# A change to a kernel

A Trainium2 kernel in raw Bass. Each change is traced through the code before it is run; then its result is given, and at the end why.

## The inputs

From the reference program:

~~~python
D_MODEL = 1024
BATCH = 1
SEQ = 512
DEPTH = 2
N_META = 16
MIX_WIDTH = D_MODEL
DIFF_WIDTH = MIX_WIDTH // 2
FOX_WIDTH = MIX_WIDTH - DIFF_WIDTH
DIFF_QK_DIM = 64
DIFF_V_DIM = 2 * DIFF_QK_DIM
DIFF_HEADS = DIFF_WIDTH // DIFF_V_DIM
FOX_HEAD_DIM = 64
FOX_HEADS = FOX_WIDTH // FOX_HEAD_DIM
ROPE_THETA = 10000.0
Q_BLOCK = 128
NORM_EPS = 1e-6
SPLITS = (DIFF_HEADS * 2 * DIFF_QK_DIM, DIFF_HEADS * 2 * DIFF_QK_DIM, DIFF_WIDTH, DIFF_WIDTH,
          FOX_WIDTH, FOX_WIDTH, FOX_WIDTH, FOX_WIDTH, FOX_HEADS)
PROJ_WIDTH = sum(SPLITS)
GRID_W = 64
CTX_LEN = 256
N_MIXERS = 4
ROPE_BASE = 10000.0
NEG_INF = -1e30
NA_HEADS = 16
NA_HEAD_DIM = D_MODEL // NA_HEADS
NA_WIN_ROWS = 8
NA_WIN_COLS = 16
RW_HEAD = 64
RW_HEADS = D_MODEL // RW_HEAD
RW_DECAY_LORA = 64
RW_ICLR_LORA = 64
RW_GATE_LORA = 128
RW_GN_EPS = 64e-5
MLA_HEADS = 16
MLA_Q_RANK = 384
MLA_KV_RANK = 256
MLA_NOPE = 64
MLA_ROPE = 32
MLA_V = 64
SWA_Q_HEADS = 16
SWA_KV_HEADS = 4
SWA_HEAD_DIM = 64
def setup_inputs(seed=0):
    out = dict(first_inputs(seed))
    for name, value in second_inputs(seed + 1).items():
        if name != "x":
            out[name + "_2"] = value
    return out
def setup_inputs(seed=0):
    import zlib
    import numpy as np
    out = dict(_drawn_inputs(seed))
    spreads = {}
    factors = {'subln_g': 5.066,
     'na_q_g_2': 8.0,
     'na_k_g_2': 8.0,
     'na_rpb_2': 5.027,
     'rw_w1_2': 6.646,
     'rw_w2_2': 6.873,
     'rw_ln_g_2': 3.751,
     'rw_ln_b_2': 21.844}
    for name, (base, spread) in spreads.items():
        noise = np.random.default_rng([zlib.crc32(name.encode()), seed]).standard_normal(out[name].shape)
        drawn = base * np.exp(spread * noise) if base else spread * noise
        out[name] = jnp.asarray(drawn.astype(out[name].dtype))
    for name, factor in factors.items():
        out[name] = (out[name] * factor).astype(out[name].dtype)
    return out
~~~

## The kernel

This version passes the check below. Parts that the changes do not touch are left out, as marked.

~~~python
from contextlib import ExitStack, contextmanager
import math
import numpy as np
import concourse.bass as bass
import concourse.mybir as mybir
F32 = mybir.dt.float32
ALU = mybir.AluOpType
ACT = mybir.ActivationFunctionType
AX = mybir.AxisListType
P = 128
BANK = 512
BANKS = 8
D = 1024
KD = D // P
SEQ = 512
LT = SEQ // P
# ... lines 17 to 19 left out
DEPTH = 2
EPS = 1e-6
HEAD = 64
CHUNK = 512
SLOTS = 3
# ... lines 25 to 30 left out
def bank(k, b, n=BANK, first=0):
    return k.psum[:, b * BANK + first:b * BANK + first + n]
@contextmanager
def stage(k, names):
    k.stage_no += 1
    sems = {n: k.nc.alloc_semaphore(f"{n}_{k.stage_no}") for n in names.split()}
    with k.nc.Block() as block:
        yield block, Named(sems)
    k.nc.clear_and_free_semaphores(list(sems.values()))
    k.nc.all_engine_barrier()
class Chain:
    def __init__(self, eng, sem, base=0):
        self.eng, self.sem, self.base, self.n = eng, sem, base, 0
    def __call__(self, ins):
        self.n += 1
        ins.then_inc(self.sem, 1)
        self.eng.wait_ge(self.sem, self.base + self.n)
def load_chunk(k, sp, c):
    slot = c % SLOTS
    for place, src in k.chunks[c]:
        sp.dma_start(place(k.ring[:, slot]), src).then_inc(k.chunk_loaded[slot], 16)
def feed(k, sp, c0, product, ends):
    for n, end in enumerate(ends):
        if c0 + n + SLOTS < len(k.chunks):
            sp.wait_ge(product, end)
            load_chunk(k, sp, c0 + n + SLOTS)
def chunk_here(k, pe, c):
    total = 16 * sum(len(k.chunks[x]) for x in range(c % SLOTS, c + 1, SLOTS))
    pe.wait_ge(k.chunk_loaded[c % SLOTS], total)
    return k.ring[:, c % SLOTS]
def columns(w, n):
    src = w[:, n * CHUNK:(n + 1) * CHUNK].rearrange("(a p) n -> p a n", p=P)
    return [(lambda slot: slot, src)]
def turn_count(segs):
    return len(segs) * KD
def turn_tensor(k, pe, s, src, segs, strided=False):
    j = 0
    block = lambda rows, t, a: src[0:rows, t, a * P:(a + 1) * P]
    if strided:
        block = lambda rows, t, a: src[0:rows, t, :].rearrange("r (f a) -> r a f", a=KD)[:, a, :]
    for tiles, rows, _ in segs:
# ... lines 72 to 81 left out
def turn_out(k, eng, s, dst, segs, scale, shift, mine, grid=False):
    j = 0
    for g, (tiles, rows, col) in enumerate(segs):
# ... lines 85 to 99 left out
def turn(k, src, dst, segs, scale=None, shift=None):
    with stage(k, "turned act_turned dve_turned") as (block, s):
        @block.tensor
        def _(pe):
            turn_tensor(k, pe, s, src, segs)
        @block.scalar
        def _(act):
            turn_out(k, act, s, dst, segs, scale, shift, 0)
        @block.vector
        def _(dve):
            turn_out(k, dve, s, dst, segs, scale, shift, 1)
def norm_turn(k, src, xn, dst, segs, scale, shift=None, strided=False, grid=False):
    nc = k.nc
    tiles = [(t, rows) for ts, rows, _ in segs for t in ts]
    with ExitStack() as mem, stage(k, "cleared summed rooted inverted normed turned act_turned dve_turned") as (block, s):
        junk = mem.enter_context(nc.sbuf_tensor(f"junk{k.stage_no}", [P, D], F32))
        stat = mem.enter_context(nc.sbuf_tensor(f"stat{k.stage_no}", [P, 3, 8], F32))
        @block.gpsimd
        def _(pool):
            nc.gpsimd.memset(stat[:, 0, :], 1.0).then_inc(s.cleared, 1)
# ... lines 120 to 131 left out
        def _(dve):
            dve.wait_ge(s.rooted, 1)
            nc.vector.reciprocal(stat[:, 2, :], stat[:, 1, :]).then_inc(s.inverted, 1)
            dve.wait_ge(s.inverted, 1)
            for n, (t, rows) in enumerate(tiles):
                nc.vector.tensor_scalar(xn[0:rows, t, :], src[0:rows, t, :], stat[0:rows, 2, n:n + 1], None,
                                        ALU.mult).then_inc(s.normed, 1)
            turn_out(k, dve, s, dst, segs, scale, shift, 1, grid)
        @block.tensor
        def _(pe):
            pe.wait_ge(s.normed, len(tiles))
            turn_tensor(k, pe, s, xn, segs, strided)
TOK = SEQ + NMETA
HSEGS = [(list(range(LT)), P, 0), ([LT], NMETA, SEQ)]
# ... lines 146 to 193 stand in the diff
                        last = nc.tensor.matmul(bank(k, b), uT[:, a, t * P:(t + 1) * P], w[:, a, :], **st)
                    else:
                        for q in range(META_PARTS):
# ... lines 197 to 235 stand in the diff
    lam_init = 0.8 - 0.6 * math.exp(-0.3 * l)
    with ExitStack() as mem, stage(k, "mirrored rotated act_step dve_step summed gated lam_exp") as (block, s):
        room = spare[:, :, :].rearrange("p a b -> p (a b)")
# ... lines 239 to 242 left out
        def _(sp):
            sp.wait_ge(s.summed, 2)
            sp.dma_start(k.decay_rows[l], ncum[:, :]).then_inc(k.decay_stored, 16)
            sp.wait_ge(k.decay_stored, 16 * (l + 1))
            sp.dma_start(nb, k.decay_rows[l].partition_broadcast(P)).then_inc(k.decay_here, 16)
        @block.tensor
        def _(pe):
            for j in range(8):
                if j >= 4:
                    pe.wait_ge(s.rotated, j - 3)
                nc.tensor.matmul(bank(k, 2 * (j % 4)), k.rope_mirror[:, :], qkT[:, j, 0:SEQ], start=True, stop=True)
                nc.tensor.matmul(bank(k, 2 * (j % 4) + 1, NMETA), k.rope_mirror[:, :], qkT[:, j, SEQ:TOK],
                                 start=True, stop=True).then_inc(s.mirrored, 1)
        @block.scalar
        def _(act):
            act.wait_ge(s.dve_step, 2)
            nc.scalar.activation(lam[:, 2:4], lam[:, 0:2], ACT.Exp).then_inc(s.lam_exp, 1)
            chain = Chain(act, s.act_step)
            chain(nc.scalar.activation(work[:, 0, :], zf[:, :], ACT.Abs))
            chain(nc.scalar.activation(work[:, 1, :], work[:, 0, :], ACT.Exp, scale=-1.0))
            chain(nc.scalar.activation(work[:, 0, :], work[:, 1, :], ACT.Ln, bias=1.0))
            for t, rows in HTILES:
                nc.scalar.activation(Z[0:rows, t, :], Z[0:rows, t, :], ACT.Silu).then_inc(s.gated, 1)
# ... lines 266 to 292 left out
    pairs = []
# ... lines 294 to 300 left out
    pairs = hybrid_pairs()
# ... lines 302 to 309 left out
        sb = lambda n, shape: mem.enter_context(nc.sbuf_tensor(f"{n}{k.stage_no}", shape, F32))
# ... lines 311 to 336 left out
            def _(sp):
                copy_bias(k, sp)
# ... lines 339 to 568 left out
        sb = lambda n, shape: mem.enter_context(nc.sbuf_tensor(f"{n}{k.stage_no}", shape, F32))
# ... lines 570 to 572 left out
        def _(pool):
            nc.gpsimd.memset(stat[:, 0, :], 1.0).then_inc(s.cleared, 1)
# ... lines 575 to 593 left out
        def _(act):
            act.wait_ge(s.summed, len(tiles))
            nc.scalar.activation(stat[:, 1, :], stat[:, 0, :], ACT.Sqrt, bias=EPS, scale=1.0 / P).then_inc(s.rooted, 1)
def add_projection(k, srcT, tiles, X, gate=None, held=()):
    nc = k.nc
    c0 = k.c
    jobs = [(n, t, rows) for n in range(2) for t, rows in tiles]
# ... lines 601 to 604 left out
        def _(sp):
            for c in held:
                if c < len(k.chunks):
                    load_chunk(k, sp, c)
            feed(k, sp, c0, s.product, [len(tiles) * (n + 1) for n in range(2)])
# ... lines 610 to 632 left out
def hybrid_layer(k, l):
    nc = k.nc
    last = l == DEPTH - 1
    with ExitStack() as mem:
        sb = lambda n, shape: mem.enter_context(nc.sbuf_tensor(f"h{l}_{n}", shape, F32))
        uT = sb("uT", [P, KD, TOK])
        O = sb("O", [P, 5, D])
        norm_turn(k, k.X, O, uT, HSEGS, lambda g, a: k.norm_cols[:, l, a:a + 1])
        with ExitStack() as inner:
            sbi = lambda n, shape: inner.enter_context(nc.sbuf_tensor(f"h{l}_{n}", shape, F32))
            qkT = sbi("qkT", [P, 16, TOK])
            V = sbi("V", [P, 5, D])
            Z = sbi("Z", [P, 5, D])
# ... lines 646 to 652 stand in the diff
            hybrid_attend(k, l, qkT, V, Z, O, lam, nb, free, not last)
            tiles = HTILES[:LT] if last else HTILES
# ... lines 655 to 658 left out
        add_projection(k, uT, tiles, k.X, held=[k.c + 2])
def second_start(k, tiles, norm):
    nc = k.nc
    with ExitStack() as mem, stage(k, "here scaled summed rooted step gain_here") as (block, s):
        sb = lambda n, shape: mem.enter_context(nc.sbuf_tensor(f"{n}{k.stage_no}", shape, F32))
        junk, stat, gain = sb("junk", [P, D]), sb("stat", [P, 3, LT]), sb("gain", [P, D])
        @block.sync
        def _(sp):
# ... lines 667 to 672 stand in the diff
        @block.scalar
        def _(act):
            if not norm:
                return
            for t in range(LT):
                if t:
                    act.wait_ge(s.summed, t)
                nc.scalar.activation(junk[:, :], k.X[:, t, :], ACT.Square,
                                     accum_out=stat[:, 0, t:t + 1]).then_inc(s.summed, 1)
            act.wait_ge(s.summed, LT)
            nc.scalar.activation(stat[:, 1, :], stat[:, 0, :], ACT.Sqrt, bias=EPS, scale=1.0 / D).then_inc(s.rooted, 1)
        @block.vector
        def _(dve):
# ... lines 686 to 693 left out
            dve.wait_ge(s.here, 16 * (len(tiles) + CT))
            nc.vector.tensor_scalar(k.na_q_cols[:, :], k.na_q_cols[:, :], HEAD ** -0.5, None, ALU.mult).then_inc(s.scaled, 1)
# ... lines 696 to 770 stand in the diff
REL_ROWS, REL_COLS = 2 * WIN_ROWS - 1, 2 * WIN_COLS - 1
GRID_ROWS = SEQ // GRID
# ... lines 773 to 775 left out
TABLE = GRID * REL_ROWS
SHIFTS = (WIN_COLS - 1) * REL_ROWS + GRID_ROWS - 1
COPY = TABLE + SHIFTS + 8
# ... lines 779 to 782 left out
NA_PAIRS = NA_HEADS // 2
def copy_bias(k, sp):
    for h in range(NA_HEADS):
        src = bass.AP(tensor=k.d["na_table"].tensor, offset=h * TABLE, ap=[[0, WIN_COLS], [0, GRID_ROWS], [1, TABLE]])
        dst = bass.AP(tensor=k.bias_rows.tensor, offset=h * P * COPY,
                      ap=[[GRID_ROWS * COPY + REL_ROWS, WIN_COLS], [COPY + 1, GRID_ROWS], [1, TABLE]])
# ... lines 789 to 797 left out
        at = v * (WIN_COLS // 2)
        last = k.nc.gpsimd.tensor_tensor(bias(h)[:, v, :].rearrange("p (x r) -> p x r", r=GRID_ROWS), table[:, at:at + STRIP, 0:GRID_ROWS],
                                         k.na_mask[:, v, :].unsqueeze(2).to_broadcast([P, STRIP, GRID_ROWS]), ALU.add)
# ... lines 801 to 803 left out
    c0 = k.c
    n_tiles = LT + CT
    heads = CHUNK // HEAD
    jobs = [(n, t) for n in range(6) for t in range(n_tiles)]
    N, NV = len(jobs), 2 * n_tiles
    FIRST_BANKS = 4
    half = KD // 2
# ... lines 811 to 819 left out
        sb = lambda n, shape: mem.enter_context(nc.sbuf_tensor(f"{n}{k.stage_no}", shape, F32))
# ... lines 821 to 839 left out
        def _(pool):
            pool.wait_ge(s.product, n_tiles * 5)
            nc.gpsimd.memset(zeros, 0.0).then_inc(s.cleared, 1)
            for h in range(2):
                shade_bias(k, pool, h, raw, bias)
# ... lines 845 to 927 left out
def neighbour_attend(k, qT, kT, V, V_between, oT, room, prob, probT):
    nc = k.nc
    tiles = LT + CT
    units = [(p, t) for p in range(NA_PAIRS) for t in range(tiles)]
    N = len(units)
    raw, bias, zeros = room
    with ExitStack() as mem, stage(k, "scored peaked exped inverted normed flipped copied valued stored") as (block, s):
# ... lines 935 to 953 left out
        def _(sp):
            for h in range(2, NA_HEADS):
                load_bias(k, sp, h, raw)
        @block.gpsimd
        def _(pool):
            for h in range(2, NA_HEADS):
                if h >= 4:
                    pool.wait_ge(s.peaked, last_latent(h // 2 - 2))
                shade_bias(k, pool, h, raw, bias)
# ... lines 963 to 1049 left out
        def _(act):
# ... lines 1051 to 1056 left out
            def copy(x):
                if x >= 2:
                    act.wait_ge(s.valued, x - 1)
                for m in range(2):
                    act.wait_ge(s.flipped, 2 * x + m + 1)
                    nc.scalar.activation(probT[:, x % 2, m, 0:extent(x)], bank(k, 4 + m, extent(x)), ACT.Copy).then_inc(s.copied, 1)
            for x in range(N + 2):
                if x < N:
# ... lines 1065 to 1079 stand in the diff
        slot = lambda n: k.ring[:, (k.c + n) % SLOTS].rearrange("p a b -> p (a b)")
        shades, probs = slot(7), slot(8)
# ... lines 1082 to 1089 left out
        room = (raw, bias, zeros)
# ... lines 1091 to 1093 left out
        wide = lambda at: probs[:, at:at + pair].rearrange("p (m e) -> p m e", m=2)
# ... lines 1095 to 1098 left out
EXPERTS = 16
CAP_L, CAP_C = 2 * SEQ // EXPERTS, 2 * CTX // EXPERTS
ROUND = 4
HALF_K = KD // 2
# ... lines 1103 to 1106 left out
    rows = "(p a) n -> p a n" if j < 4 else "(a p) n -> p a n"
# ... lines 1108 to 1116 left out
        sb = lambda n, shape: mem.enter_context(nc.sbuf_tensor(f"{n}{k.stage_no}", shape, F32))
        stat = sb("stat", [P, 2, 8])
        affT, left, rank = sb("affT", [EXPERTS, TOK2]), sb("left", [EXPERTS, TOK2]), sb("rank", [EXPERTS, TOK2])
        ones = sb("ones", [EXPERTS, SEQ])
# ... lines 1121 to 1123 left out
        def _(sp):
            for t, _ in tiles:
                sp.dma_start(k.rows[t * P:(t + 1) * P, :], xn[:, t, :]).then_inc(k.rows_stored, 16)
            for t, _ in tiles:
                sp.dma_start(sums[t * P:(t + 1) * P, :], k.X[:, t, :]).then_inc(k.sums_stored, 16)
# ... lines 1129 to 1145 left out
        def _(act):
            act.wait_ge(s.step, 4)
            nc.scalar.activation(raw[:, :, :], raw[:, :, :], ACT.Exp).then_inc(s.exped, 1)
# ... lines 1149 to 1181 left out
def experts(k, l, aff, slot, sums, room_a, room_b, with_ctx):
    nc = k.nc
    c0 = k.c
# ... lines 1185 to 1195 left out
    wide = lambda r: slice(r.at * streams[0].width, r.at * streams[0].width + r.width)
# ... lines 1197 to 1203 left out
    onehot, at = carve(flat_a, 0, 2, nt, P)
    pair, at = carve(flat_a, at, 2, nt, 2)
    gate, at = carve(flat_a, at, ROUND, 4)
    xinT, at = carve(flat_a, at, 2, KD, M)
    hidT, at = carve(flat_a, at, KD, M)
    assert at <= (LT + CT) * D
    xg, at = carve(flat_b, 0, 2, D)
    y, at = carve(flat_b, at, 2, D)
    hid, at = carve(flat_b, at, W)
    silu, at = carve(flat_b, at, W)
    labels, at = carve(flat_b, at, 2 * P + LT + CT)
# ... lines 1215 to 1218 left out
    with ExitStack() as mem, stage(k, "labels_here labelled onehot placed listed begun even_here odd_here xin_flipped xin_ready up silued hid_ready flipped "
                                      "hid_copied down y_ready scattered weighted reloaded") as (block, s):
        index = mem.enter_context(nc.sbuf_tensor(f"index{k.stage_no}", [P, ROUND], mybir.dt.int32))
# ... lines 1222 to 1351 left out
        def _(dve):
# ... lines 1353 to 1360 left out
            def list_tokens(x):
                for r in streams:
                    rows = slice(r.first, r.first + r.n)
                    nc.vector.tensor_copy(index[rows, x:x + 1], bank(k, 7, 1, INDEX_AT + 2 * r.at)[rows, :])
                nc.vector.tensor_copy(gate[:, x, 0:2 * NS], bank(k, 7, 2 * NS, INDEX_AT)).then_inc(s.listed, 1)
# ... lines 1366 to 1372 stand in the diff
                        last = nc.vector.tensor_tensor(rows(h, r), got, col(GAIN, h, r), ALU.mult)
                last.then_inc(s.weighted, 1)
                dve.wait_ge(s.weighted, part + 1)
# ... lines 1376 to 1380 left out
            for b in range(2):
                nc.vector.tensor_copy(pair[:, b, :, 0:1], token_id.unsqueeze(2)).then_inc(s.labelled, 1)
# ... lines 1383 to 1390 left out
            with dve.Fori(0, EXPERTS // ROUND) as it:
                for x in range(ROUND):
# ... lines 1393 to 1405 left out
                    for r in streams:
                        for q in range(r.parts):
                            mine, cols = slice(q * r.n, (q + 1) * r.n), slice(q * r.width, (q + 1) * r.width)
# ... lines 1409 to 1413 left out
def expert_layer(k, l, with_ctx):
    nc = k.nc
    A, B, C, E = k.big
    feat = lambda buf: buf[:, :, :].rearrange("p a b -> p (a b)").rearrange("p (a b) -> p a b", a=KD)
# ... lines 1418 to 1424 stand in the diff
        route(k, l, feat(B), A, sums, aff, slot, tiles)
        experts(k, l, aff, slot, sums, C, E, with_ctx)
CH = 64
PAIRS = 8
# ... lines 1429 to 1444 left out
    halves = lambda name: [columns(d[name][0], n) for n in range(2)]
    return [lora1] + halves("rw_w_r_2") + halves("rw_w_v_2") + halves("rw_w_k_2") + [lora2, [], []] + halves("rw_w_o_2")
def rwkv_project(k, hT, xx, bufs, tw, ta, tg, R, V, K):
    nc = k.nc
    c0 = k.c
# ... lines 1450 to 1452 left out
    jobs = [(0, 0, 0, t) for t in tokens] + [(1, 0, 2 * CH, t) for t in tokens] + [(2, 0, 4 * CH, tokens[0])]
# ... lines 1454 to 1456 left out
    end = [max(j for j, x in enumerate(jobs) if x[0] == m) + 1 for m in range(6)]
    chunk_end = [max(j for j, x in enumerate(jobs) if x[1] == c) + 1 for c in range(7)]
# ... lines 1459 to 1465 stand in the diff
                h, x = hT[:, :, first:first + n], xx[:, :, first:first + n]
# ... lines 1467 to 1488 left out
        def _(act):
            out(k, act, s, jobs, range(len(jobs)), 0, tw, ta, tg, R, V, K)
# ... lines 1491 to 1509 left out
        m, c, at, moving = jobs[j]
# ... lines 1511 to 1513 left out
        done = (s.act_out, s.dve_out)[mine]
        got = bank(k, j % BANKS)
# ... lines 1516 to 1527 left out
        dst = {0: tw, 1: ta, 2: tg}.get(m)
        dst = dst[:, first:first + n] if dst is not None else (R if m == 3 else K)[:, f, first:first + n]
# ... lines 1530 to 1542 left out
        def _(sp):
            sp.dma_start(head_spread, k.d["head_spread"]).then_inc(s.table_here, 16)
            sp.dma_start(k.x_saved, k.X[:, 0:LT, :]).then_inc(s.saved, 16)
            sp.wait_ge(s.saved, 16)
# ... lines 1547 to 1619 left out
    pairs = lambda t, z: own(t, z).rearrange("p (a x) -> p a x", a=PAIRS)
# ... lines 1621 to 1707 left out
                def after(who, z, it, name):
                    wait(ev[who][z].sem, ev[who][z].value(it, name))
# ... lines 1710 to 1830 left out
                def after(who, z, it, name):
                    act.wait_ge(ev[who][z].sem, ev[who][z].value(it, name))
# ... lines 1833 to 1900 left out
                def after(who, z, it, name):
                    dve.wait_ge(ev[who][z].sem, ev[who][z].value(it, name))
# ... lines 1903 to 2045 left out
        def _(pool):
            nc.gpsimd.tensor_tensor(v3, v3, over(bonus[:, :, :].rearrange("p c a -> p (c a)")), ALU.mult).then_inc(s.bonused, 1)
# ... lines 2048 to 2099 left out
        def _(sp):
            for c in range(k.c, k.c + 3):
                if c + SLOTS < len(k.chunks):
                    load_chunk(k, sp, c + SLOTS)
    k.c += 3
def rwkv_layer(k):
    nc = k.nc
# ... lines 2107 to 2113 stand in the diff
        twc, tac = sb("twc", [P, CH]), sb("tac", [P, CH])
        d_end = sb("d_end", [P, DIRS * PAIRS])
# ... lines 2116 to 2118 left out
        V = flat(C).rearrange("p (c a i) -> p c a i", c=TOK2 // CH, a=PAIRS)
        rwkv_project(k, feat(A), feat(E), (feat(B), feat(C)), tw, ta, tg, R, V, feat(E))
        K, KK = feat(E), feat(A)
# ... lines 2122 to 2125 left out
        room = [left[:, 0:D], left[:, D:2 * D], k.gates[:, 1, :], k.gates[:, 3, :]]
# ... lines 2127 to 2130 left out
        room = flat(A)
# ... lines 2132 to 2137 left out
def weight_chunks(d, layers):
    chunks = []
    for l in range(DEPTH):
        if f"hybrid{l}" in layers:
# ... lines 2142 to 2151 stand in the diff
            chunks += rwkv_chunks(d)
        if f"moe{l}" in layers:
            chunks += [[(half_rows, expert_chunk(d, l, e, j))] for e in range(EXPERTS) for j in range(W_CHUNKS)]
    return chunks
# ... lines 2156 to 2164 stand in the diff
    "a0_cols": [P, DIRS * PAIRS], "running": [P, DIRS, 2 * CH], "before_m": [P, DIRS, CH],
    "upto_m": [P, DIRS, CH], "eye2": [P, CH], "head_ones": [P, P],
# ... lines 2167 to 2172 left out
def resident(k, mem, shapes):
    tiles = {n: mem.enter_context(k.nc.sbuf_tensor(f"{n}_sb", s, F32)) for n, s in shapes.items()}
    k.update(tiles)
    return tiles
def load_resident(k, sp, tiles, here):
    total = 0
    for name, t in tiles.items():
        src = k.d[name]
        if name == "lam_vec":
            src = src.partition_broadcast(P)
        sp.dma_start(t[:], src).then_inc(here, 16)
        total += 16
    return total
def build(nc, d, out, layers):
    k = Named(nc=nc, d=d, stage_no=0, c=0)
    k.chunks = weight_chunks(d, layers)
# ... lines 2189 to 2194 stand in the diff
    k.sums = nc.dram_tensor("sums", [TOK2, D], F32).ap()
    k.out = out[0]
    k.rows_stored, k.sums_stored, k.n_stored = nc.alloc_semaphore("rows_stored"), nc.alloc_semaphore("sums_stored"), 0
    k.x_saved = nc.dram_tensor("x_saved", [P, LT, D], F32).ap()
    with ExitStack() as mem:
        k.psum = mem.enter_context(nc.psum_tensor("psum", [P, BANKS * BANK], F32))
        k.ring = mem.enter_context(nc.sbuf_tensor("ring", [P, SLOTS, KD, CHUNK], F32))
# ... lines 2202 to 2210 stand in the diff
                    for t in range(LT):
                        sp.dma_start(k.X[:, t, :], d["x"][0, t * P:(t + 1) * P, :]).then_inc(s.here, 16)
                    sp.dma_start(k.X[0:NMETA, LT, :], d["meta_tokens"]).then_inc(s.here, 16)
# ... lines 2214 to 2219 stand in the diff
                    for l in range(DEPTH):
                        init = 0.8 - 0.6 * math.exp(-0.3 * l)
                        nc.vector.tensor_scalar(k.subln_cols[:, l, :], k.subln_cols[:, l, :], 1.0 - init, None,
                                                ALU.mult).then_inc(s.scaled, 1)
# ... lines 2224 to 2226 left out
        with ExitStack() as second:
            sb = lambda n, shape: second.enter_context(nc.sbuf_tensor(n, shape, F32))
# ... lines 2229 to 2240 stand in the diff
                    rwkv_layer(k)
# ... lines 2242 to 2248 left out
        def _(sp):
            for t in range(LT):
                sp.dma_start(k.out[t * P:(t + 1) * P, :], k.X[:, t, :]).then_inc(s.stored, 16)
            sp.wait_ge(s.stored, 16 * LT)
def host_arrays(inputs):
# ... lines 2254 to 2256 left out
    half = HEAD // 2
# ... lines 2258 to 2270 left out
    cols = lambda v: np.ascontiguousarray(np.moveaxis(v.reshape(v.shape[:-1] + (-1, P)), -1, 0))
# ... lines 2272 to 2275 left out
    a["w_forget"] = np.ascontiguousarray(a["w_in"][:, :, 4096:].reshape(DEPTH, KD, P, FOX_HEADS).transpose(2, 0, 1, 3))
# ... lines 2277 to 2283 stand in the diff
    inside = (c[None, :] >= start) & (c[None, :] < start + WIN_COLS)
# ... lines 2285 to 2325 left out
~~~

## The check

Each version is built for the chip and then run in the instruction-level simulator with its race detector on. The run must end, and the outputs must be finite and agree with the reference within bounds. A version can fail by a data race, a semaphore race, a deadlock, NaN or inf, wrong values, a read of memory that it has not written, or a refusal by the build. The simulator fills memory that was never written with NaN and refuses most reads of bytes that still belong to an earlier tile.

## Change 1, to the kernel above

~~~diff
--- before.py
+++ after.py
@@ -146,48 +146,142 @@
 HTILES = [(t, P) for t in range(LT)] + [(LT, NMETA)]
 DIFF_HEADS = 4
 FOX_HEADS = 8
-def hybrid_project(k, l, uT, qkT, V, Z, zf):
+def mod_schedule():
+    wide = [j for j in range(FEATURE_JOBS)] + [FEATURE_JOBS + j for j in range(4 * len(HTILES)) if HTILES[j % len(HTILES)][1] == P]
+    units = {}
+    n = 0
+    for i, j in enumerate(wide):
+        count = 4 if FEATURE_JOBS <= i < FEATURE_JOBS + 6 else 3
+        units[j] = list(range(n, min(n + count, MOD_UNITS)))
+        n += len(units[j])
+    sums = {}
+    for j, mine in units.items():
+        for u in mine:
+            if u % KD == KD - 1:
+                sums.setdefault(j + 1, []).append(u // KD)
+    return units, sums
+FEATURE_JOBS = 16
+MOD_CHUNKS = 12
+MOD_UNITS = MOD_CHUNKS * KD
+MOD_BUFS = 4
+MOD_X = {0: 0, 1: 1, 3: 2, 4: 3}
+def hybrid_project(k, l, uT, qkT, V, Z, zf, spare):
     nc = k.nc
     c0 = k.c
-    jobs = 16
+    jobs = FEATURE_JOBS
     rows_jobs = 4 * len(HTILES)
     NH = TOK // 2
     halves = [slice(h * NH, (h + 1) * NH) for h in range(2)]
     META_PARTS = 4
     meta_part = lambda q: slice(q * P // META_PARTS, q * P // META_PARTS + NMETA)
     meta_cols = lambda q: slice(q * CHUNK // META_PARTS, (q + 1) * CHUNK // META_PARTS)
-    with stage(k, "wf_here product act_out dve_out") as (block, s):
+    SLOTS_F, SLOTS_R = 3, 5
+    units, sums = mod_schedule()
+    room = spare[:, :, :].rearrange("p a b -> p (a b)")
+    ada = lambda u: room[:, u % MOD_BUFS * CHUNK:(u % MOD_BUFS + 1) * CHUNK]
+    acc = lambda n: room[:, (MOD_BUFS + 2 * (n % 2)) * CHUNK:(MOD_BUFS + 2 * (n % 2) + 2) * CHUNK].rearrange("p (r e) -> p r e", r=2)
+    QW = CHUNK // 2
+    gate_at = (MOD_BUFS + 4) * CHUNK
+    gate_row = lambda i: room[:, gate_at + i % 2 * QW:gate_at + (i % 2 + 1) * QW]
+    gate_chunks = [n for n in range(MOD_CHUNKS) if n // 2 not in MOD_X]
+    ends = [4 * (n + 1) for n in range(4)] + [jobs + 1 + len(HTILES) * (n + 1) for n in range(3)]
+    with stage(k, "wf_here product act_out dve_out ada_here gate_bias acc summed gate_made gate_out") as (block, s):
         @block.sync
         def _(sp):
-            feed(k, sp, c0, s.product, [4 * (n + 1) for n in range(4)]
-                 + [jobs + 1 + len(HTILES) * (n + 1) for n in range(3)])
+            w = k.d["ada_w_2"][l]
+            def load_unit(u):
+                n, a = u // KD, u % KD
+                if u >= MOD_BUFS:
+                    sp.wait_ge(s.acc, 2 * (u - MOD_BUFS) + 2)
+                sp.dma_start(ada(u), w[a * P:(a + 1) * P, n * CHUNK:(n + 1) * CHUNK]).then_inc(s.ada_here, 16)
+            def load_gate_bias(i):
+                at = gate_chunks[i] * CHUNK
+                for q in range(4):
+                    src = k.d["ada_b_2"][l, at + q % 2 * QW:at + (q % 2 + 1) * QW]
+                    sp.dma_start(gate_row(i)[q * P // 4:(q + 1) * P // 4, :], src.partition_broadcast(P // 4)).then_inc(s.gate_bias, 16)
+            def store_gate(i):
+                n = gate_chunks[i]
+                sp.wait_ge(s.gate_out, i + 1)
+                dst = k.gate_rows[l, n // 6 * 2:n // 6 * 2 + 2, n % 2 * CHUNK:(n % 2 + 1) * CHUNK].rearrange("r (h e) -> r h e", h=2)
+                for r in range(2):
+                    sp.dma_start(dst[r], gate_row(i)[r * P // 2:(r + 1) * P // 2:P // 4, :]).then_inc(k.gates_stored, 16)
+            for u in range(MOD_BUFS):
+                load_unit(u)
+            for i in range(2):
+                load_gate_bias(i)
+            done, n_gate = 0, 0
+            for j in range(jobs + rows_jobs):
+                made = j + 1 + (j >= jobs)
+                for u in units.get(j, ()):
+                    if u + MOD_BUFS < MOD_UNITS:
+                        load_unit(u + MOD_BUFS)
+                if done < len(ends) and made == ends[done]:
+                    if c0 + done + SLOTS < len(k.chunks):
+                        sp.wait_ge(s.product, ends[done])
+                        load_chunk(k, sp, c0 + done + SLOTS)
+                    done += 1
+                for n in sums.get(j - 1, ()):
+                    if n in gate_chunks:
+                        store_gate(n_gate)
+                        if n_gate + 2 < len(gate_chunks):
+                            sp.wait_ge(k.gates_stored, 32 * (len(gate_chunks) * l + n_gate + 1))
+                            load_gate_bias(n_gate + 2)
+                        n_gate += 1
+            assert done == len(ends) and n_gate == len(gate_chunks)
         @block.tensor
         def _(pe):
+            def add_up(n):
+                pe.wait_ge(s.acc, 2 * KD * (n + 1))
+                sec, half = n // 2, n % 2
+                if sec not in MOD_X:
+                    i = gate_chunks.index(n)
+                    if i:
+                        pe.wait_ge(s.gate_out, i)
+                    for q in range(4):
+                        last = nc.tensor.matmul(bank(k, 1, QW)[q * P // 4:(q + 1) * P // 4, :], k.ones[:, :],
+                                                acc(n)[:, q // 2, q % 2 * QW:(q % 2 + 1) * QW], start=True, stop=True)
+                    last.then_inc(s.summed, 1)
+                    return
+                for r in range(2):
+                    part = acc(n)[:, r, :]
+                    for a in range(KD // 2 if sec < 3 else KD):
+                        if sec < 3:
+                            col, block_of, rows = half * KD // 2 + a, part[:, a * P:(a + 1) * P], slice(0, P)
+                        else:
+                            col, block_of = a, part.rearrange("p (f a) -> p a f", a=KD)[:, a, :]
+                            rows = slice(half * P // 2, (half + 1) * P // 2)
+                        last = nc.tensor.matmul(bank(k, 0, 1, (MOD_X[sec] * KD + col) * 2 + r)[rows, :], block_of, k.ones[:, 0:1],
+                                                start=True, stop=True)
+                last.then_inc(s.summed, 1)
             for j in range(jobs):
                 c, f = c0 + j // 4, j % 4
                 w = chunk_here(k, pe, c)
-                if j >= 4:
-                    pe.wait_ge(s.act_out, j - 3)
-                    pe.wait_ge(s.dve_out, j - 3)
+                if j >= SLOTS_F:
+                    pe.wait_ge(s.act_out, j - SLOTS_F + 1)
+                    pe.wait_ge(s.dve_out, j - SLOTS_F + 1)
                 for a in range(KD):
                     st = dict(start=a == 0, stop=a == KD - 1)
                     for h in range(2):
-                        last = nc.tensor.matmul(bank(k, 2 * (j % 4) + h, NH), w[:, a, f * P:(f + 1) * P], uT[:, a, halves[h]], **st)
+                        last = nc.tensor.matmul(bank(k, 2 + 2 * (j % SLOTS_F) + h, NH), w[:, a, f * P:(f + 1) * P],
+                                                uT[:, a, halves[h]], **st)
                 last.then_inc(s.product, 1)
+                for n in sums.get(j, ()):
+                    add_up(n)
             pe.wait_ge(s.act_out, jobs)
             pe.wait_ge(s.dve_out, jobs)
+            pe.wait_ge(s.gate_out, sum(n in gate_chunks for j in range(jobs) for n in sums.get(j, ())))
             wf = k.w_forget[:, l]
             for a in range(KD):
                 st = dict(start=a == 0, stop=a == KD - 1)
                 for h in range(2):
-                    last = nc.tensor.matmul(bank(k, h, NH)[0:FOX_HEADS, :], wf[:, a, :], uT[:, a, halves[h]], **st)
+                    last = nc.tensor.matmul(bank(k, (1, 7)[h], NH)[0:FOX_HEADS, :], wf[:, a, :], uT[:, a, halves[h]], **st)
             last.then_inc(s.product, 1)
             for j in range(rows_jobs):
                 c, (t, rows) = c0 + 4 + j // len(HTILES), HTILES[j % len(HTILES)]
                 w = chunk_here(k, pe, c)
-                b = 2 + j % 6
-                if j >= 6:
-                    pe.wait_ge((s.act_out, s.dve_out)[j % 2], jobs + 1 + (j - 6) // 2 + 1)
+                b = 2 + j % SLOTS_R
+                if j >= SLOTS_R:
+                    pe.wait_ge((s.act_out, s.dve_out)[(j - SLOTS_R) % 2], jobs + 1 + (j - SLOTS_R) // 2 + 1)
                 for a in range(KD):
                     st = dict(start=a == 0, stop=a == KD - 1)
                     if rows == P:
@@ -197,39 +291,71 @@
                             last = nc.tensor.matmul(bank(k, b, CHUNK // META_PARTS)[meta_part(q), :], uT[:, a, SEQ:TOK],
                                                     w[:, a, meta_cols(q)], **st)
                 last.then_inc(s.product, 1)
-        def rows_out(eng, mine):
+                for n in sums.get(jobs + j, ()):
+                    if n in gate_chunks:
+                        pe.wait_ge(s.act_out, jobs + 1)
+                    add_up(n)
+        def rows_out(eng, mine, after):
             for j in range(rows_jobs):
-                if j % 2 != mine:
-                    continue
-                n, (t, rows) = j // len(HTILES), HTILES[j % len(HTILES)]
-                eng.wait_ge(s.product, jobs + 1 + j + 1)
-                got = bank(k, 2 + j % 6)
-                out = (V, V, Z, Z)[n][0:rows, t, (n % 2) * CHUNK:(n % 2 + 1) * CHUNK]
-                pairs = [(out, got)]
-                if rows < P:
-                    pairs = [(out[:, meta_cols(q)], got[meta_part(q), 0:CHUNK // META_PARTS]) for q in range(META_PARTS)]
-                for into, part in pairs:
-                    last = nc.scalar.activation(into, part, ACT.Copy) if mine == 0 else nc.vector.tensor_copy(into, part)
-                last.then_inc((s.act_out, s.dve_out)[mine], 1)
+                if j % 2 == mine:
+                    n, (t, rows) = j // len(HTILES), HTILES[j % len(HTILES)]
+                    eng.wait_ge(s.product, jobs + 1 + j + 1)
+                    got = bank(k, 2 + j % SLOTS_R)
+                    out = (V, V, Z, Z)[n][0:rows, t, (n % 2) * CHUNK:(n % 2 + 1) * CHUNK]
+                    pairs = [(out, got)]
+                    if rows < P:
+                        pairs = [(out[:, meta_cols(q)], got[meta_part(q), 0:CHUNK // META_PARTS]) for q in range(META_PARTS)]
+                    for into, part in pairs:
+                        last = nc.scalar.activation(into, part, ACT.Copy) if mine == 0 else nc.vector.tensor_copy(into, part)
+                    last.then_inc((s.act_out, s.dve_out)[mine], 1)
+                after(jobs + j)
         @block.scalar
         def _(act):
             for j in range(jobs):
                 act.wait_ge(s.product, j + 1)
-                nc.scalar.mul(qkT[:, j, halves[0]], bank(k, 2 * (j % 4), NH), (0.125, 1.0)[j // 4 % 2]).then_inc(s.act_out, 1)
+                nc.scalar.mul(qkT[:, j, halves[0]], bank(k, 2 + 2 * (j % SLOTS_F), NH), (0.125, 1.0)[j // 4 % 2]).then_inc(s.act_out, 1)
             act.wait_ge(s.product, jobs + 1)
-            nc.scalar.activation(zf[:, halves[0]], bank(k, 0, NH)[0:FOX_HEADS, :], ACT.Identity,
+            nc.scalar.activation(zf[:, halves[0]], bank(k, 1, NH)[0:FOX_HEADS, :], ACT.Identity,
                                  bias=k.b_forget[:, l:l + 1]).then_inc(s.act_out, 1)
-            rows_out(act, 0)
+            rows_out(act, 0, lambda j: None)
         @block.vector
         def _(dve):
+            def modulate(j):
+                for u in units.get(j, ()):
+                    n, a = u // KD, u % KD
+                    if a == 0 and n >= 2:
+                        dve.wait_ge(s.summed, n - 1)
+                    dve.wait_ge(s.ada_here, 16 * (u + 1))
+                    for r in range(2):
+                        into, by = acc(n)[:, r, :], k.cond_silu[:, a, r:r + 1]
+                        if a == 0:
+                            nc.vector.tensor_scalar(into, ada(u), by, None, ALU.mult).then_inc(s.acc, 1)
+                        else:
+                            dve.wait_ge(s.acc, 2 * u + r - 1)
+                            nc.vector.scalar_tensor_tensor(into, ada(u), by, into, ALU.mult, ALU.add).then_inc(s.acc, 1)
+                for n in sums.get(j - 1, ()):
+                    if n in gate_chunks:
+                        i = gate_chunks.index(n)
+                        dve.wait_ge(s.summed, n + 1)
+                        dve.wait_ge(s.gate_bias, 64 * (i + 1))
+                        nc.vector.tensor_tensor(gate_row(i), bank(k, 1, QW), gate_row(i), ALU.add).then_inc(s.gate_out, 1)
             for j in range(jobs):
                 dve.wait_ge(s.product, j + 1)
-                nc.vector.tensor_scalar(qkT[:, j, halves[1]], bank(k, 2 * (j % 4) + 1, NH), (0.125, 1.0)[j // 4 % 2], None,
+                nc.vector.tensor_scalar(qkT[:, j, halves[1]], bank(k, 2 + 2 * (j % SLOTS_F) + 1, NH), (0.125, 1.0)[j // 4 % 2], None,
                                         ALU.mult).then_inc(s.dve_out, 1)
+                modulate(j)
             dve.wait_ge(s.product, jobs + 1)
-            nc.vector.tensor_scalar(zf[:, halves[1]], bank(k, 1, NH)[0:FOX_HEADS, :], k.b_forget[:, l:l + 1], None,
+            nc.vector.tensor_scalar(zf[:, halves[1]], bank(k, 7, NH)[0:FOX_HEADS, :], k.b_forget[:, l:l + 1], None,
                                     ALU.add).then_inc(s.dve_out, 1)
-            rows_out(dve, 1)
+            rows_out(dve, 1, modulate)
+            dve.wait_ge(s.summed, MOD_CHUNKS)
+            cols = k.mod_cols[l][:, :, :, :]
+            chain = Chain(dve, s.gate_made)
+            chain(nc.vector.tensor_tensor(cols, bank(k, 0, 64).rearrange("p (s a r) -> p s a r", s=4, a=KD),
+                                          k.mod_bias[:, l].unsqueeze(3).to_broadcast([P, 4, KD, 2]), ALU.add))
+            for x, g in ((GAIN, k.norm1_cols), (2 + GAIN, k.norm2_cols)):
+                chain(nc.vector.scalar_tensor_tensor(cols[:, x], cols[:, x], 1.0,
+                                                     g[:, l, :].unsqueeze(2).to_broadcast([P, KD, 2]), ALU.add, ALU.mult))
     k.c += 8
 def hybrid_prepare(k, l, qkT, Z, zf, ncum, lam, spare, nb):
     nc = k.nc
@@ -646,7 +772,7 @@
             zf = sbi("zf", [FOX_HEADS, TOK])
             ncum = sbi("ncum", [FOX_HEADS, TOK])
             lam = sbi("lam", [P, 8])
-            hybrid_project(k, l, uT, qkT, V, Z, zf)
+            hybrid_project(k, l, uT, qkT, V, Z, zf, O)
             nb = uT[:, :, :]
             hybrid_prepare(k, l, qkT, Z, zf, ncum, lam, O, nb)
             free = k.ring[:, (k.c + 2) % SLOTS].rearrange("p a b -> p (a b)")
@@ -667,6 +793,10 @@
             if norm:
                 sp.dma_start(gain[:, :], k.d["final_g"].partition_broadcast(P)).then_inc(s.gain_here, 16)
             total = load_resident(k, sp, tiles, s.here)
+            sp.wait_ge(k.gates_stored, DEPTH * 128)
+            for g in range(4):
+                sp.dma_start(k.gates[:, g, :], k.gate_rows[0, g].partition_broadcast(P)).then_inc(k.gates_here, 16)
+            sp.wait_ge(k.gates_here, 64)
             for t in range(CT):
                 sp.dma_start(k.X[:, LT + t, :], k.d["ctx_2"][0, t * P:(t + 1) * P, :]).then_inc(s.here, 16)
             sp.wait_ge(s.here, total + 16 * CT)
@@ -696,75 +826,7 @@
 TOK2 = SEQ + CTX
 SEGS2 = [(list(range(LT)), P, 0), (list(range(LT, LT + CT)), P, SEQ)]
 TILES2 = [(t, P) for t in range(LT + CT)]
-SECTIONS = 6
 SHIFT, GAIN = 0, 1
-def modulation(k, l):
-    nc = k.nc
-    c0 = k.c
-    n_chunks = SECTIONS * D // CHUNK
-    mods = k.big[0][0:2, :, :].rearrange("p a b -> p (a b)")
-    offset = k.big[1][0:2, :, :].rearrange("p a b -> p (a b)")
-    PARTS = 4
-    PW, CW = P // PARTS, CHUNK // PARTS
-    with stage(k, "bias_here cond_ready product moved added turned columned gate_made gate_out step") as (block, s):
-        @block.sync
-        def _(sp):
-            sp.dma_start(offset, k.d["ada_b_2"][l].partition_broadcast(2)).then_inc(s.bias_here, 16)
-            feed(k, sp, c0, s.product, range(1, n_chunks + 1))
-        @block.scalar
-        def _(act):
-            nc.scalar.activation(k.cond_silu[:, :, :], k.cond[:, :, :], ACT.Silu).then_inc(s.cond_ready, 1)
-            for j in range(8):
-                act.wait_ge(s.gate_made, j + 1)
-                nc.scalar.activation(k.gates[:, j // 2, j % 2 * CHUNK:(j % 2 + 1) * CHUNK], bank(k, j % 4),
-                                     ACT.Copy).then_inc(s.gate_out, 1)
-        @block.tensor
-        def _(pe):
-            pe.wait_ge(s.cond_ready, 1)
-            for n in range(n_chunks):
-                w = chunk_here(k, pe, c0 + n)
-                if n >= 6:
-                    pe.wait_ge(s.added, n - 5)
-                for a in range(KD):
-                    for q in range(PARTS):
-                        last = nc.tensor.matmul(bank(k, n % 6, CW)[q * PW:q * PW + 2, :], k.cond_silu[:, a, :],
-                                                w[:, a, q * CW:(q + 1) * CW], start=a == 0, stop=a == KD - 1)
-                last.then_inc(s.product, 1)
-            pe.wait_ge(s.added, n_chunks)
-            for x, sec in enumerate((0, 1, 3, 4)):
-                for a in range(KD):
-                    at = sec * D + a * P
-                    part = mods[:, at:at + P]
-                    if sec >= 3:
-                        part = mods[:, sec * D:(sec + 1) * D].rearrange("r (f a) -> r a f", a=KD)[:, a, :]
-                    last = nc.tensor.transpose(bank(k, 6, 2, (x * KD + a) * 2), part, k.ident[0:2, 0:2])
-            last.then_inc(s.turned, 1)
-            for j in range(8):
-                g, half = j // 2, j % 2
-                at = (2, 5)[g // 2] * D + half * CHUNK
-                if j >= 4:
-                    pe.wait_ge(s.gate_out, j - 3)
-                nc.tensor.matmul(bank(k, j % 4), k.pick_row[:, g % 2, :], mods[:, at:at + CHUNK],
-                                 start=True, stop=True).then_inc(s.gate_made, 1)
-        @block.vector
-        def _(dve):
-            dve.wait_ge(s.bias_here, 16)
-            for n in range(n_chunks):
-                dve.wait_ge(s.product, n + 1)
-                for q in range(PARTS):
-                    last = nc.vector.tensor_copy(mods[:, n * CHUNK + q * CW:n * CHUNK + (q + 1) * CW],
-                                                 bank(k, n % 6, CW)[q * PW:q * PW + 2, :])
-                last.then_inc(s.moved, 1)
-                dve.wait_ge(s.moved, n + 1)
-                m = mods[:, n * CHUNK:(n + 1) * CHUNK]
-                nc.vector.tensor_tensor(m, m, offset[:, n * CHUNK:(n + 1) * CHUNK], ALU.add).then_inc(s.added, 1)
-            dve.wait_ge(s.turned, 1)
-            chain = Chain(dve, s.step)
-            chain(nc.vector.tensor_copy(k.mod_cols[:, :, :, :].rearrange("p s a r -> p (s a r)"), bank(k, 6, 64)))
-            for x, g in ((1, k.norm1_cols), (3, k.norm2_cols)):
-                chain(nc.vector.scalar_tensor_tensor(k.mod_cols[:, x, :, :], k.mod_cols[:, x, :, :], 1.0,
-                                                     g[:, l, :].unsqueeze(2).to_broadcast([P, KD, 2]), ALU.add, ALU.mult))
-    k.c += n_chunks
 NA_HEADS = 16
 GRID = 64
 WIN_ROWS, WIN_COLS = 8, 16
@@ -1065,15 +1127,15 @@
                     exponent(x)
                 if x >= 2:
                     copy(x - 2)
-def modulated_norm(k, which, xn, dst, segs, grid=False):
-    col = lambda x: lambda g, a: k.mod_cols[:, 2 * which + x, a, g:g + 1]
+def modulated_norm(k, l, which, xn, dst, segs, grid=False):
+    col = lambda x: lambda g, a: k.mod_cols[l][:, 2 * which + x, a, g:g + 1]
     norm_turn(k, k.X, xn, dst, segs, col(GAIN), col(SHIFT), strided=which == 1, grid=grid)
 def neighbour_layer(k, j):
     nc = k.nc
     A, B, C, V = k.big
     flat = lambda buf: buf[:, :, :].rearrange("p a b -> p (a b)")
     feat = lambda buf: flat(buf).rearrange("p (a b) -> p a b", a=KD)
-    modulated_norm(k, 0, B, feat(A), SEGS2, grid=True)
+    modulated_norm(k, j, 0, B, feat(A), SEGS2, grid=True)
     with ExitStack() as mem:
         sb = lambda n, shape: mem.enter_context(nc.sbuf_tensor(f"na_{n}", shape, F32))
         V_between = sb("V_between", [P, LT - 1, D])
@@ -1366,7 +1428,7 @@
             def modulate(part, b):
                 dve.wait_ge(s.xin_flipped, part + 1)
                 rows = lambda h, r: xinT[:, b, h * HALF_K:(h + 1) * HALF_K, r.first:r.first + r.n]
-                col = lambda c, h, r: k.mod_cols[:, 2 + c, h * HALF_K:(h + 1) * HALF_K, r.at].unsqueeze(2).to_broadcast([P, HALF_K, r.n])
+                col = lambda c, h, r: k.mod_cols[l][:, 2 + c, h * HALF_K:(h + 1) * HALF_K, r.at].unsqueeze(2).to_broadcast([P, HALF_K, r.n])
                 for h in range(2):
                     for r in streams:
                         got = bank(k, 6 + h, HALF_K * M).rearrange("p (a m) -> p a m", a=HALF_K)[:, :, r.first:r.first + r.n]
@@ -1418,7 +1480,7 @@
     segs = SEGS2 if with_ctx else SEGS2[:1]
     tiles = TILES2 if with_ctx else TILES2[:LT]
     sums = k.sums if with_ctx else k.out
-    modulated_norm(k, 1, A, feat(B), segs)
+    modulated_norm(k, l, 1, A, feat(B), segs)
     with ExitStack() as mem:
         aff = mem.enter_context(nc.sbuf_tensor(f"aff{l}", [P, LT + CT, EPAD], F32))
         slot = mem.enter_context(nc.sbuf_tensor(f"slot{l}", [P, LT + CT, EPAD], F32))
@@ -1459,7 +1521,10 @@
     with stage(k, "shifted mixed product act_out dve_out") as (block, s):
         @block.sync
         def _(sp):
+            for g in (0, 2):
+                sp.dma_start(k.gates[:, g, :], k.gate_rows[1, g].partition_broadcast(P)).then_inc(k.gates_here, 16)
             feed(k, sp, c0, s.product, chunk_end)
+            sp.wait_ge(k.gates_here, 96)
         @block.vector
         def _(dve):
             for first, n in tokens:
@@ -2107,7 +2172,7 @@
     A, B, C, E = k.big
     flat = lambda buf: buf[:, :, :].rearrange("p a b -> p (a b)")
     feat = lambda buf: flat(buf).rearrange("p (a b) -> p a b", a=KD)
-    modulated_norm(k, 0, B, feat(A), SEGS2)
+    modulated_norm(k, 1, 0, B, feat(A), SEGS2)
     with ExitStack() as mem:
         sb = lambda n, shape: mem.enter_context(nc.sbuf_tensor(f"rw_{n}", shape, F32))
         R = sb("R", [P, KD, SEQ])
@@ -2142,10 +2207,8 @@
             w = d["w_in"][l]
             chunks += [columns(w, n) for n in (0, 1, 4, 5, 2, 6, 3, 7)]
             chunks += [columns(d["w_out"][l], n) for n in range(2)]
-    p = {n: d[n + "_2"] for n in ("ada_w", "na_w_qkv", "na_w_o")}
+    p = {n: d[n + "_2"] for n in ("na_w_qkv", "na_w_o")}
     for l in range(DEPTH):
-        if f"ada{l}" in layers:
-            chunks += [columns(p["ada_w"][l], n) for n in range(SECTIONS * D // CHUNK)]
         if l == 0 and "na" in layers:
             chunks += [columns(p["na_w_qkv"][0], n) for n in (4, 5, 2, 3, 0, 1)] + [columns(p["na_w_o"][0], n) for n in range(2)]
         if l == 1 and "rwkv" in layers:
@@ -2156,9 +2219,9 @@
 RESIDENT = {
     "ident": [P, P],
     "norm_cols": [P, DEPTH, KD],
+    "cond": [P, KD, 2], "norm1_cols": [P, DEPTH, KD], "norm2_cols": [P, DEPTH, KD], "mod_bias": [P, DEPTH, 4, KD],
 }
 SECOND_RESIDENT = {
-    "cond": [P, KD, 2], "norm1_cols": [P, DEPTH, KD], "norm2_cols": [P, DEPTH, KD], "pick_row": [2, 2, P],
     "na_q_cols": [P, 1], "na_k_cols": [P, 1], "na_mask": [P, VARIANTS, STRIP],
     "router": [P, DEPTH, KD, EXPERTS],
     "mix_cols": [P, 6, KD], "kk_cols": [P, KD], "ka_cols": [P, PAIRS], "rk_cols": [P, PAIRS],
@@ -2189,6 +2252,8 @@
     k.bias_rows = nc.dram_tensor("bias_rows", [NA_HEADS, P, COPY], F32).ap()
     k.bias_stored = nc.alloc_semaphore("bias_stored")
     k.bias_here, k.shaded = nc.alloc_semaphore("bias_here"), nc.alloc_semaphore("bias_shaded")
+    k.gate_rows = nc.dram_tensor("gate_rows", [DEPTH, 4, D], F32).ap()
+    k.gates_stored, k.gates_here = nc.alloc_semaphore("gates_stored"), nc.alloc_semaphore("gates_here")
     k.decay_rows = nc.dram_tensor("decay_rows", [DEPTH, FOX_HEADS, TOK], F32).ap()
     k.decay_stored, k.decay_here = nc.alloc_semaphore("decay_stored"), nc.alloc_semaphore("decay_here")
     k.rows = nc.dram_tensor("rows", [TOK2, D], F32).ap()
@@ -2202,9 +2267,12 @@
         k.X = mem.enter_context(nc.sbuf_tensor("X", [P, LT + CT, D], F32))
         k.chunk_loaded = [nc.alloc_semaphore(f"chunk_loaded{n}") for n in range(SLOTS)]
         always = resident(k, mem, RESIDENT)
+        k.mod_cols = [mem.enter_context(nc.sbuf_tensor(f"mod_cols{l}", [P, 4, KD, 2], F32)) for l in range(DEPTH)]
+        k.cond_silu = mem.enter_context(nc.sbuf_tensor("cond_silu", [P, KD, 2], F32))
+        k.ones = mem.enter_context(nc.sbuf_tensor("ones", [P, P // 4], F32))
         with ExitStack() as first:
             mine = resident(k, first, HYBRID_RESIDENT)
-            with stage(k, "here scaled") as (block, s):
+            with stage(k, "here scaled ones_set cond_ready") as (block, s):
                 @block.sync
                 def _(sp):
                     total = load_resident(k, sp, {**always, **mine}, s.here)
@@ -2214,6 +2282,15 @@
                     for c in range(min(SLOTS, len(k.chunks))):
                         load_chunk(k, sp, c)
                     sp.wait_ge(s.here, total + 16 * (LT + 1))
+                    sp.wait_ge(s.ones_set, 1)
+                    sp.wait_ge(s.cond_ready, 1)
+                @block.gpsimd
+                def _(pool):
+                    nc.gpsimd.memset(k.ones[:, :], 1.0).then_inc(s.ones_set, 1)
+                @block.scalar
+                def _(act):
+                    act.wait_ge(s.here, 16 * (len(always) + len(mine) + LT + 1))
+                    nc.scalar.activation(k.cond_silu[:, :, :], k.cond[:, :, :], ACT.Silu).then_inc(s.cond_ready, 1)
                 @block.vector
                 def _(dve):
                     dve.wait_ge(s.here, 16 * (len(always) + len(mine) + LT + 1))
@@ -2229,12 +2306,8 @@
             mine = resident(k, second, SECOND_RESIDENT)
             k.big = [sb(f"big{n}", [P, LT + CT, D]) for n in range(4)]
             k.gates = sb("gates", [P, 4, D])
-            k.mod_cols = sb("mod_cols", [P, 4, KD, 2])
-            k.cond_silu = sb("cond_silu", [P, KD, 2])
             second_start(k, mine, "final" in layers)
             for l in range(DEPTH):
-                if f"ada{l}" in layers:
-                    modulation(k, l)
                 if l == 0 and "na" in layers:
                     neighbour_layer(k, 0)
                 if l == 1 and "rwkv" in layers:
@@ -2277,7 +2350,9 @@
     a["cond"] = cols(np.stack([a["c_2"][0], a["c_ctx_2"]], axis=0)).transpose(0, 2, 1).copy()
     a["norm1_cols"] = cols(a["norm1_g_2"])
     a["norm2_cols"] = np.ascontiguousarray(a["norm2_g_2"].reshape(DEPTH, P, KD).transpose(1, 0, 2))
-    a["pick_row"] = np.repeat(np.eye(2, dtype=f)[:, :, None], P, axis=2)
+    b = a["ada_b_2"].reshape(DEPTH, 6, D)
+    a["mod_bias"] = np.ascontiguousarray(np.stack([b[:, x].reshape(DEPTH, KD, P).transpose(2, 0, 1) for x in (0, 1)]
+                                                  + [b[:, x].reshape(DEPTH, P, KD).transpose(1, 0, 2) for x in (3, 4)], axis=2))
     a["na_q_cols"], a["na_k_cols"] = (np.tile(a[n].T, (2, 1)) for n in ("na_q_g_2", "na_k_g_2"))
     c = np.arange(GRID)
     start = np.clip(c - WIN_COLS // 2, 0, GRID - WIN_COLS)[:, None]
~~~

### Trace

1. Hunks in order.
- `mod_schedule` and constants: 96 units of `ada_w_2` (12 chunks x 8) spread over projection jobs.
- `hybrid_project`: feature banks 2..7, forget banks 1 and 7, row banks 2..6, modulation columns in bank 0, gate sums in bank 1. O is scratch: ada 0:2048, acc 2048:4096, gate rows 4096:4608. New semaphores are `ada_here`, `gate_bias`, `acc`, `summed`, `gate_made`, `gate_out`, `gates_stored`.
- `hybrid_layer` passes O. `second_start` loads `k.gates` from DRAM.
- `modulation` goes; `mod_cols` becomes a per-layer list in its users.
- `rwkv_project` reloads gates 0 and 2. The ada chunks leave the ring.
- Residents move, `gate_rows` is added, the start stage makes `ones` and `cond_silu`, and the host makes `mod_bias`.

2. Schedule by hand. The wide jobs are 0..15, then 16-19, 21-24, 26-29, 31-34, which is 32 jobs. Positions 16..21 take 4 units and the others 3. Job 0 has units 0-2, job 15 has 45-47, job 22 has 68-71, job 32 has 93-95, and jobs 33 and 34 have none. All 96 are covered. `sums` is 3:[0], 6:[1], 8:[2], 11:[3], 14:[4], 16:[5], 18:[6], 20:[7], 23:[8], 27:[9], 30:[10], 33:[11]. `gate_chunks` is 4, 5, 10, 11.

3. Can TensorE and VectorE block each other? `add_up(0)` at job 3 waits acc 16, reached in `modulate(2)`. Unit 16 (job 5) waits summed 1, from job 3. Unit 48 (job 16) waits summed 5, from job 14. Unit 80 (job 26) waits summed 9, from job 23. Unit 88 (job 29) waits summed 10, from job 27. `add_up(11)` at 33 waits acc 192, reached in `modulate(32)`. The gate adds run in `modulate` 15, 17, 31 and 34, each after its sum. Every wait points to an earlier job, so there is no cycle. `rows_out` calls `after(jobs + j)` outside the parity test, so VectorE visits every job.

4. The sync queue. `load_unit(u)` waits `2 * (u - MOD_BUFS) + 2`, both accumulates of the slot's former unit. Units 45-47 are issued when jobs 13 and 14 are handled. `ends` is 4, 8, 12, 16, 22, 27, 32; `made` equals these at j = 3, 7, 11, 15, 20, 25, 30. Seven ring loads cover c0+3 to c0+9, and c0+7, needed at row job 15, is issued at 22 products. At j=15 `store_gate(0)` waits gate_out 1, met in `modulate(15)`, whose units are already issued. No hang appears.

5. PSUM slots. Feature job 3 waits `j - SLOTS_F + 1` = 1 on both engines and reuses banks 2 and 3. Row job 5 waits on the engine of row 0, count 18, and reuses bank 2. The forget product in bank 1 waits gate_out 1; `sums` below 16 holds one gate chunk, so the count is right. `add_up(5)` rewrites bank 1 after `pe.wait_ge(s.act_out, jobs + 1)` and gate_out 1. Later gate sums wait gate_out 2 and 3. Bank 7 is not used by the rows. Bank 0 is read once, after summed 12. Each N=1 product has start and stop set; the Trainium skill's PSUM page says the first-matmul flag clears bits and not data, so neighbouring columns survive.

6. Accumulate order. `dve.wait_ge(s.acc, 2 * u + r - 1)`: for u=1, r=0 it is 1, the r=0 write of unit 0. For u=95, r=1 it is 190, that of unit 94. The same-engine read-after-write is fenced. A new chunk's overwrite waits summed n-1, so TensorE is done with chunk n-2.

7. Values. For sections 0 and 1, half h and block a give column 4h+a, matching the (KD, P) bias. For 3 and 4 the feature is (64h+f)*8+a in partition 64h+f, column a, matching reshape(P, KD). Gate quarter q holds r=q//2 and columns of half q%2, and its bias uses the same offset. Rows `n // 6 * 2` give 0,1 for chunks 4,5 and 2,3 for 10,11, the old gate order. The +1 and norm gain follow through `Chain`.

8. Operands. Gate output is 32 partitions at 0/32/64/96 from a [P,32] stationary. Column output is 64 partitions at 0 or 64. VectorE takes one PSUM tensor with one SBUF tensor, fp32 throughout. The partition-stepped source `P // 4` is a DMA step in dim 0 only.

9. Does one `ada_here` prove unit u landed? Up to four loads are in flight and the wait is `16 * (u + 1)`. The Trainium skill's DMA page warns that two DMAs in flight sharing a semaphore can meet a count before the earlier has fully landed. The ring uses one semaphore per slot, so it avoids this. `gate_bias` has the same form: two groups are issued before either is waited for. A detector that lets loads of one queue finish out of order would report it; one that orders a queue's completions would not. No printed line settles which, so this stays open.

10. Are the gate stores finished before O is reused? Stores 0 and 1 are waited for through `32 * (len(gate_chunks) * l + n_gate + 1)`. Stores 2 and 3 have no wait before `DEPTH * 128` in `second_start`. Layer 1's norm writes `xn[0:rows, t, :]` for t=4, partition 0, which includes columns 4096:4608 of O if both layers' O share an address. The only link is later traffic of the sync queue that is waited for, such as `k.decay_stored`. On hardware that is a completion order only on the SDMA engines that both DMAs use. The spare carving in `hybrid_prepare` is left out. This is open on the same point as step 9.

11. Starts and hand-overs. `k.cond_silu` is written after all `here` loads, with `cond` now in `RESIDENT`; `ones` comes from the memset; the stage barrier precedes their readers. `gates_stored` reaches 2*4*32 = 256, as waited. `gates_here` is 64 then 96, each the full issued total. Gates 1 and 3 stay free for rwkv scratch. Dropping 12 ring chunks per layer keeps slots modulo 3.

12. Space. New bytes in the first phase are about 1.1 KiB per partition. The second phase loses `pick_row` and does not grow. The first-phase total cannot be formed.

13. Weighing. Counts, banks, values and the job order close. The riskiest new access is VectorE's read of `ada(u)`, guarded by `dve.wait_ge(s.ada_here, 16 * (u + 1))`, with the unwaited last gate stores beside it. Both fail only if same-queue DMA completions are treated as unordered. A pass is somewhat more likely; otherwise a semaphore race is the first thing met, then a data race on O.

Verdict before the run: it passes the check (chance of passing: 60 in 100).

### Result

The version failed with a semaphore race.

~~~text
SemaphoreRace: DVE (I-1298) waits for semaphore $116 ada_here_3 >= 16, which can be met by SP (I-259) (incremented it to 16) and also by SP (I-262) (incremented it to 64): on hardware the wait may pass after either.
~~~

## Trying a fix

Step 9 found it: DVE's I-1298 wants `ada_here_3` ($116) at 16 for unit 0, while SP's I-259 and I-262 are the first and fourth loads (16, 64). Each slot needs its own semaphore. `gate_bias` shares the slip; step 10's last gate stores get a wait as well.

~~~diff
--- before.py
+++ after.py
@@ -186,5 +186,9 @@
     gate_chunks = [n for n in range(MOD_CHUNKS) if n // 2 not in MOD_X]
     ends = [4 * (n + 1) for n in range(4)] + [jobs + 1 + len(HTILES) * (n + 1) for n in range(3)]
-    with stage(k, "wf_here product act_out dve_out ada_here gate_bias acc summed gate_made gate_out") as (block, s):
+    with stage(k, "wf_here product act_out dve_out ada_here0 ada_here1 ada_here2 ada_here3 gate_bias0 gate_bias1 "
+                  "acc summed gate_made gate_out") as (block, s):
+        ada_here = (s.ada_here0, s.ada_here1, s.ada_here2, s.ada_here3)
+        bias_in = (s.gate_bias0, s.gate_bias1)
+        assert len(ada_here) == MOD_BUFS
         @block.sync
         def _(sp):
@@ -194,10 +198,10 @@
                 if u >= MOD_BUFS:
                     sp.wait_ge(s.acc, 2 * (u - MOD_BUFS) + 2)
-                sp.dma_start(ada(u), w[a * P:(a + 1) * P, n * CHUNK:(n + 1) * CHUNK]).then_inc(s.ada_here, 16)
+                sp.dma_start(ada(u), w[a * P:(a + 1) * P, n * CHUNK:(n + 1) * CHUNK]).then_inc(ada_here[u % MOD_BUFS], 16)
             def load_gate_bias(i):
                 at = gate_chunks[i] * CHUNK
                 for q in range(4):
                     src = k.d["ada_b_2"][l, at + q % 2 * QW:at + (q % 2 + 1) * QW]
-                    sp.dma_start(gate_row(i)[q * P // 4:(q + 1) * P // 4, :], src.partition_broadcast(P // 4)).then_inc(s.gate_bias, 16)
+                    sp.dma_start(gate_row(i)[q * P // 4:(q + 1) * P // 4, :], src.partition_broadcast(P // 4)).then_inc(bias_in[i % 2], 16)
             def store_gate(i):
                 n = gate_chunks[i]
@@ -229,4 +233,5 @@
                         n_gate += 1
             assert done == len(ends) and n_gate == len(gate_chunks)
+            sp.wait_ge(k.gates_stored, 32 * len(gate_chunks) * (l + 1))
         @block.tensor
         def _(pe):
@@ -326,5 +331,5 @@
                     if a == 0 and n >= 2:
                         dve.wait_ge(s.summed, n - 1)
-                    dve.wait_ge(s.ada_here, 16 * (u + 1))
+                    dve.wait_ge(ada_here[u % MOD_BUFS], 16 * (u // MOD_BUFS + 1))
                     for r in range(2):
                         into, by = acc(n)[:, r, :], k.cond_silu[:, a, r:r + 1]
@@ -338,5 +343,5 @@
                         i = gate_chunks.index(n)
                         dve.wait_ge(s.summed, n + 1)
-                        dve.wait_ge(s.gate_bias, 64 * (i + 1))
+                        dve.wait_ge(bias_in[i % 2], 64 * (i // 2 + 1))
                         nc.vector.tensor_tensor(gate_row(i), bank(k, 1, QW), gate_row(i), ALU.add).then_inc(s.gate_out, 1)
             for j in range(jobs):
~~~

Load u + 4 waits for both accumulates of unit u, which follow VectorE's wait, so each slot's next increment comes after the counted one. Bias group i + 2 likewise follows store i and its `gate_out`. The end wait is 128 per layer and equals all stores issued, so `O` is free at the barrier. Four more semaphores are needed. The remaining risk is a fault the first one hid, in the space total, the modulation values or the left-out lines. Chance of passing: 77 in 100.

The patched version passed the check.

The pass confirms that one semaphore per buffer closes the reported race. The end wait cures a separate suspicion, which the pass does not bear out. It gives up the overlap of each layer's last gate stores with later stages. The modulation keeps its place in the projection, and the patched version was not run on a chip.

## Why change 1 failed

An increment that a wait does not count is safe if it is ordered after that wait, or after the increments counted; the prologue's later loads were neither. The Trainium skill's DMA page gives the mechanism: up to 16 engines post increments independently, and stale bytes were observed on trn2, so a chip could read them here too. Before the change these weights came through the ring, protected by `chunk_loaded[slot]`.

The trace in hindsight. Step 9 reached the fault, quoted the wait and cited the warning, then left it open: "No printed line settles which". It allowed that a checker might order one queue's completions. The DMA page denies that order, saying completion is "not FIFO per issuing engine". With unit 0's wait at 16 and four loads already issued, the step should have closed as a semaphore race. Step 13 then put the pass above it.

Step 10's suspicion about gate stores 2 and 3 was never reached by the failing run, and the patched version adds a wait for them. Its statement that these stores have no wait before `DEPTH * 128` is false for layer 0: layer 1's first `32 * (len(gate_chunks) * l + n_gate + 1)` is 160, which takes all of layer 0's 128. That wait still comes after layer 1's norm has written O. Its remark that later traffic gives a completion order only on the SDMA engines that both DMAs use is true, and a reuse of O needs only the stores' reads to be over: within one queue of one DMA engine, a later packet's write comes after an earlier packet's read, and these stores read O. Nothing is ordered across engines, so this need not cover every reuse.

Step 8 has a slip without effect: the column output is 64 partitions only for sections 3 and 4, and sections 0 and 1 write all 128 through `slice(0, P)`.

To carry over. When a change streams DMAs into several buffers, compare each wait's threshold with the total that can be issued on that semaphore before the wait passes. If an increment beyond the threshold is ordered neither after the wait nor after the increments it counts, either the wait must count it too, or it must be issued later, or it needs another semaphore, as each in-flight buffer has here. This holds even when all the DMAs come from one queue.
